# Decoder step with conditioned norms, gated feed-forward, attention and pooling

A Trainium2 kernel in Tile, and a series of changes to it. Each change is traced through the code, then its result is given.

The kernel runs two layers, each a feed-forward part, a mixer (prompt attention, sample attention over caches, window pooling) and a second feed-forward part. Weights arrive as `wraw` tiles on `nc.sync`, are split by ScalarE and VectorE into a high and a low half, and are multiplied on TensorE as high·high, low·high and high·low products summed in PSUM. The modulation values `mods`, but for the first two of layer 0, come from `araw` tiles that `on_tile` loads at set weight tiles and `ada_use` multiplies, four quarters to a group. A build-time clock decides where side tasks (query and key norm, prompts, sample, pooling) are written among the matmuls of the main loop. Tile slots, data dependences and the issue order of each queue do the ordering on the chip.

## The inputs

The reference program's inputs, by name, type and shape:

~~~text
x_prompt: float32 [1, 256, 1024]
x_sample: float32 [8, 1, 1024]
cache_k_g0: float32 [2, 8, 128, 4, 64]
cache_v_g0: float32 [2, 8, 128, 4, 64]
cache_k_g1: float32 [2, 8, 256, 4, 64]
cache_v_g1: float32 [2, 8, 256, 4, 64]
cache_k_g2: float32 [2, 8, 256, 4, 64]
cache_v_g2: float32 [2, 8, 256, 4, 64]
state_pool: float32 [2, 8, 15, 256]
c_prompt: float32 [1, 1024]
c_sample: float32 [8, 1024]
w_ada: float32 [2, 1024, 9216]
b_ada: float32 [2, 9216]
norm_g: float32 [2, 3, 1024]
ffn_w1: float32 [2, 2, 1024, 5632]
ffn_w2: float32 [2, 2, 2816, 1024]
w_in: float32 [2, 1024, 4608]
q_norm_g: float32 [2, 64]
k_norm_g: float32 [2, 64]
w_oa: float32 [2, 768, 1024]
pool_w: float32 [2, 4, 64, 64]
pool_scale: float32 [2, 256]
w_op: float32 [2, 256, 1024]
w_out: float32 [2, 1024, 1024]
~~~

## The kernel

This version passes the check below. Parts that the changes do not touch are left out, as marked.

~~~python
import heapq
from contextlib import ExitStack
import concourse.bass as bass
import concourse.tile as tile
from concourse import mybir
from concourse._compat import with_exitstack
F32 = mybir.dt.float32
F32R = mybir.dt.float32r
I32 = mybir.dt.int32
AF = mybir.ActivationFunctionType
OP = mybir.AluOpType
AX = mybir.AxisListType
PSUM = bass.MemoryType.PSUM
P = 128
D = 1024
KC = 8
FF = 2816
FC = 22
NP = 256
NS = 8
NT = NP + NS
DEPTH = 2
EPS = 1e-6
SEGS = ((0, 32), (32, 16), (48, 4))
PIECES = (([(0, 0, 13)], 0, 13), ([(0, 0, 13)], 13, 13), ([(0, 0, 6), (1, 6, 7)], 26, 13),
          ([(1, 0, 9), (2, 9, 4)], 39, 13))
ADA_BUFS = 7
ADA_LOAD = (set(range(4, 26)) | {36, 40, 53, 54, 55, 56, 57, 60, 61, 62, 63, 64, 77, 79, 81, 83, 85, 87, 89},
            {2, 3, 4, 5, 6, 7, 8, 10, 11, 12, 17, 18, 20, 22, 23, 25, 26, 36, 40, 53, 54, 55, 56})
ADA_USE = ({10: 5, 15: 5, 20: 5, 66: 5}, {9: 5, 15: 5})
ADA_SPAN = (5, 14)
FIRST = ((0, 2), (2, 4), (4, 6), (6, 8))
FIRST_LOADS = (("a", 0), ("w", 0), ("a", 1), ("w", 1), ("a", 2), ("w", 2), ("a", 3), ("w", 3))
FIRST_ORDER = (("warm", 28), ("use", 0, 1), ("warm", 3), ("rms",), ("high", 0), ("high", 1), ("norm", 0), ("low", 0),
               ("low", 2), ("warm", 12), ("use", 1, 1), ("mm", 0, 0), ("low", 1), ("low", 3), ("use", 1, 0), ("high", 2),
               ("norm", 1), ("low", 4), ("high", 3), ("low", 6), ("warm", 8), ("mm", 1, 0), ("use", 2, 1), ("mm", 0, 1),
               ("mm", 1, 1), ("low", 5), ("low", 7), ("use", 2, 0), ("norm", 2), ("warm", 6), ("mm", 2, 0), ("mm", 2, 1),
# ... lines 38 to 40 left out
SLOPES = [2.0 ** (-8.0 * h / 12) for h in range(1, 13)]
C_DIST = 0
C_BO = C_DIST + 256 + 384
C_CNT = C_BO + 36
C_I2 = C_CNT + 2 * 16
C_FM = C_I2 + 64
C_G = C_FM + 2
C_PM = C_G + 16
C_BLK = C_PM + 2
C_NEG = C_BLK + 128
C_SB = C_NEG + 128
C_IW = C_SB + 55
C_LM = C_IW + 2
C_N = C_LM + 1
F_ID = 0
F_C = F_ID + 128
F_N = F_C + KC * 32
R_B = 0
R_G = R_B + DEPTH * 72
R_QG = R_G + DEPTH * 24
R_KG = R_QG + DEPTH
R_PS = R_KG + DEPTH
R_N = R_PS + DEPTH * 2
class Clock:
    LATENCY = 0.35
    def __init__(self):
        self.t, self.n, self.tasks = 0.0, 0, []
        self.free_at = {}
    def free(self, what):
        while self.free_at.get(what, 0.0) > self.t:
            yield min(self.free_at[what] - self.t, 0.3)
    def hold(self, what, eng=None):
        self.free_at[what] = eng.t + self.LATENCY if eng else 1e9
    def spawn(self, gen, delay=0.0):
        self.n += 1
        heapq.heappush(self.tasks, (self.t + delay, self.n, gen))
    def run(self, until):
        while self.tasks and self.tasks[0][0] <= until:
            _, n, gen = heapq.heappop(self.tasks)
            d = next(gen, None)
            if d is not None:
                heapq.heappush(self.tasks, (self.t + d, n, gen))
    def tick(self, dt):
        self.t += dt
        self.run(self.t)
    def drain(self):
        while self.tasks:
            self.t = max(self.t, self.tasks[0][0])
            self.run(self.t)
class Engine:
    def __init__(self, eng, clock, fixed, each):
        self.eng, self.clock, self.fixed, self.each, self.t = eng, clock, fixed, each, 0.0
    def __getattr__(self, name):
        f = getattr(self.eng, name)
        def emit(*a, **k):
            n = 1
            for d in (a[1] if name == "tensor_reduce" else a[0]).shape[1:]:
                n *= d
            self.t = max(self.t, self.clock.t + 0.2) + self.fixed + self.each * n
            return f(*a, **k)
        return emit
    def done(self):
        return max(0.0, self.t - self.clock.t) + Clock.LATENCY
class Weights:
    RAW, HI, LO = 3, 4, 4
    def __init__(self, nc, act, vec, src, raw_pool, hi_pool, lo_pool, on_tile):
        self.nc, self.A, self.V = nc, act, vec
        self.rp, self.hp, self.lp = raw_pool, hi_pool, lo_pool
        self.on_tile, self.bufs = on_tile, self.HI
        self.src, self.n = src, src.shape[0]
        self.raw, self.hi, self.lo = {}, {}, {}
        self.loaded = self.high = self.low = self.seen = 0
    def load_to(self, n):
        while self.loaded < min(n, self.n):
            t = self.rp.tile([P, 16 * 128], F32, name="wraw")
            self.nc.sync.dma_start(t, self.src[self.loaded])
            self.raw[self.loaded] = t
            self.loaded += 1
    def half(self, i):
        return self.raw[i // 2][:, (i % 2) * 1024:(i % 2) * 1024 + 1024]
    def high_to(self, n):
        while self.high < min(n, 2 * self.n):
            i = self.high
            self.load_to(i // 2 + 1)
            self.hi[i] = self.hp.tile([P, 1024], F32R, name="whi", bufs=self.bufs)
            self.A.copy(self.hi[i], self.half(i))
            self.high += 1
    def low_one(self, n):
        j, c = n // 2, n % 2 * 512
        if j not in self.lo:
            self.lo[j] = self.lp.tile([P, 1024], F32R, name="wlo", bufs=self.bufs)
        self.V.tensor_tensor(self.lo[j][:, c:c + 512], self.half(j)[:, c:c + 512],
                                     self.hi[j][:, c:c + 512].bitcast(F32), op=OP.subtract)
    def low_to(self, n):
        while self.low < min(n, 4 * self.n):
            i, c = self.low // 2, self.low % 2 * 512
            self.high_to(i + 1)
            if c == 0:
                self.lo[i] = self.lp.tile([P, 1024], F32R, name="wlo", bufs=self.bufs)
            self.V.tensor_tensor(self.lo[i][:, c:c + 512], self.half(i)[:, c:c + 512],
                                         self.hi[i][:, c:c + 512].bitcast(F32), op=OP.subtract)
            self.low += 1
    def get(self, b, ahead=True):
        t, i = b // 16, b // 8
        if ahead:
            while self.seen <= t:
                self.on_tile(self.seen)
                self.seen += 1
            self.high_to(i + self.HI)
            self.low_to(b // 4 + 2 * self.LO - 2)
            self.load_to(t + self.RAW)
        c = (b % 8) * 128
        return self.hi[i][:, c:c + 128], self.lo[i][:, c:c + 128]
@with_exitstack
def decoder_step_kernel(ctx: ExitStack, tc: tile.TileContext, wts, ada0, ada, xin, first_in, consts_in, sel_in,
# ... lines 156 to 158 left out
    pool = lambda name, bufs, **kw: ctx.enter_context(tc.tile_pool(name=name, bufs=bufs, **kw))
# ... lines 160 to 174 left out
    V = Engine(nc.vector, clock, 0.07, 1.04e-3)
    A = Engine(nc.scalar, clock, 0.15, 0.86e-3)
    G = Engine(nc.gpsimd, clock, 0.15, 2.2e-3)
    fc = cst.tile([P, F_N], F32, name="fc")
    nc.scalar.dma_start(fc, first_in)
    par = cst.tile([P, R_N], F32, name="par")
    nc.sync.dma_start(par, params_in)
    x = cst.tile([P, KC, NT], F32, name="x")
    cc = cst.tile([P, C_N], F32, name="cc")
    hs = cst.tile([P, 12, P], F32R, name="hs")
    ident = fc[:, F_ID:F_ID + 128]
    ones_d = cst.tile([P, P], F32, name="ones_d")
# ... lines 187 to 189 left out
    qg8 = cst.tile([P, DEPTH], F32, name="qg8")
    cst1 = ones_d[:, 0:1]
    acc = cst.tile([P, 288], F32, name="acc")
    G.memset(acc[:, NT:288], 1.0)
    mods = [modp.tile([P, 9, KC, 9], F32, name="mods") for _ in range(DEPTH)]
# ... lines 195 to 197 left out
    def ada_use(n):
        done = []
        for _ in range(min(n, len(ada_raw))):
            (l, k, q), t = ada_raw.pop(0)
            if q == 0:
                if l * 9 + k - 2 in ADA_SPAN:
                    ada_acc["pa"] = ps_ada.tile([P, 256], F32, name="pa")
                else:
                    ada_acc["pa"] = ps_sc.tile([P, 256], F32, name="pa", tag="sc")
            pa = ada_acc["pa"]
            for r in range(2):
                for c in range(4):
                    nc.tensor.matmul(pa[32 * c:32 * c + 32], sc_t[:, 2 * q + r], t[:, r, c],
                                     start=(q + r == 0), stop=(q == 3 and r == 1), tile_position=(0, 32 * c))
            clock.t += 0.93
            if q == 3:
                done.append((l, k, 0, KC, pa))
        return done
    def ada_group(n):
        done = ada_use(n)
        yield 1.0
        for d in done:
            ada_finish(*d)
    def ada_steps(l, k, m0, m1, pa):
        n = m1 - m0
        tt = sml.tile([P, KC, 32], F32, name="tt", bufs=1)
# ... lines 224 to 233 left out
        elif k % 3 == 2:
            V.tensor_scalar(dst, dst, 0.5, None, op0=OP.mult)
    def ada_finish(*args):
        for _ in ada_steps(*args):
            pass
    class Filler:
        def __init__(self, pool_, n):
            self.pool, self.n, self.done = pool_, n, []
            now["fill"] = self
        def load(self):
            if not ada_order:
                return
            a = ada_order.pop(0)
            if -self.n % ADA_BUFS < 2:
                t = adap.tile([P, 2, 4, 256], F32, name="araw", bufs=2)
            else:
                t = self.pool.tile([P, 2, 4, 256], F32, name="araw", tag="ax", bufs=ADA_BUFS - 2)
            self.n -= 1
            l, k, q = a
            nc.sync.dma_start(t, ada[(l * 9 + k) * 4 + q - 8].rearrange("p (k c n) -> p k c n", k=2, c=4))
            ada_raw.append((a, t))
        def use(self, n):
            self.done += ada_use(n)
        def finish(self):
            while self.done:
                ada_finish(*self.done.pop(0))
    now = {}
    copies = []
    for kv in range(2):
        copies.append((og0[kv], cg0[kv]))
        for src, dst in ((cg1, og1), (cg2, og2)):
            for i in range(4):
                copies.append((dst[kv, :, 2 * i:2 * i + 2], src[kv, :, 2 * i:2 * i + 2]))
    copies.append((opool, cpool))
    COPY_AT = ({77, 79, 81}, {25, 27, 29} | set(range(60, 92, 2)))
    def on_tile(t):
        l, u = divmod(t, wts.shape[0] // DEPTH)
        if u in ADA_LOAD[l] and "fill" in now:
            now["fill"].load()
        if u in ADA_USE[l]:
            clock.spawn(ada_group(ADA_USE[l][u]), 2.5)
        if t == 4:
            nc.sync.dma_start(cc, consts_in)
            w = W.raw[t]
            G.tensor_copy(sml.tile([P, 1], F32, name="tab"), w[:, 0:1])
            nc.gpsimd.dma_start(hs, sel_in)
        if u in COPY_AT[l] and copies:
            o, i = copies.pop(0)
            nc.sync.dma_start(o, i)
    W = Weights(nc, A, V, wts, rawp, hip, lop, on_tile)
    def rsqrt(v, y, t, a, side=iter(())):
        V.tensor_scalar(t, v.bitcast(I32), 1, None, op0=OP.logical_shift_right)
        next(side, None)
        V.tensor_scalar(y.bitcast(I32), t, -1.0, 1595932665.0, op0=OP.mult, op1=OP.add)
        next(side, None)
        V.scalar_tensor_tensor(a, y, -0.703952253, y, op0=OP.mult, op1=OP.mult)
        next(side, None)
        V.tensor_tensor(a, a, v, op=OP.mult)
        next(side, None)
        V.scalar_tensor_tensor(y, a, 0.703952253 * 2.38924456, y, op0=OP.add, op1=OP.mult)
        next(side, None)
        V.tensor_tensor(a, y, y, op=OP.mult)
        next(side, None)
        V.tensor_tensor(a, a, v, op=OP.mult)
        next(side, None)
        V.scalar_tensor_tensor(a, a, -10.0 / 3.0, a, op0=OP.add, op1=OP.mult)
        next(side, None)
        V.scalar_tensor_tensor(y, a, 5.0, y, op0=OP.add, op1=OP.mult)
    def sumsq(m):
        if m == 0:
            A.activation(acc[:, 0:NT], x[:, 0], AF.Square)
            return
        sq = sml.tile([P, NT], F32, name="sq", bufs=4)
        A.activation(sq, x[:, m], AF.Square)
        yield 0.0 if m == KC - 1 else A.done()
        V.scalar_tensor_tensor(acc[:, 0:NT], acc[:, 0:NT], EPS * D / P if m == KC - 1 else 0.0, sq,
                                       op0=OP.add, op1=OP.add)
    def rms(side=iter(())):
        ps = ps_oo.tile([P, 288], F32, name="oo")
        nc.tensor.matmul(ps, ones_d, acc, start=True, stop=True)
        vt = sml.tile([P, 9, 32], F32, name="vt", bufs=1)
        next(side, None)
        V.transpose(vt.rearrange("p b r -> p (b r)"), ps)
        return vt
    def rms_rows(vt, side=iter(())):
        y = sml.tile([P, 9], F32, name="ny")
        rsqrt(vt[:, :, 0], y, sml.tile([P, 9], I32, name="nt"), sml.tile([P, 9], F32, name="na"), side)
        rb = sml.tile([P, 9, 32], F32, name="rb", bufs=1)
        rb = rb.rearrange("p b r -> p (b r)")
        V.transpose(rb, y.unsqueeze(2).to_broadcast([P, 9, 32]))
        return rb
    def h_samples(l, i, m0, m1):
        md = mods[l]
        n = m1 - m0
        hs = sml.tile([P, KC, NS], F32, name="hs")[:, 0:n]
# ... lines 329 to 338 left out
    def h_scale(l, i, m, rb, t):
        V.scalar_tensor_tensor(t, x[:, m, 0:NP], mods[l][:, 3 * i + 1, m, 0:1], rb[:, 0:NP],
                                       op0=OP.mult, op1=OP.mult)
    def h_shift(l, i, m, hi, t):
        A.activation(hi[:, m, 0:NP], t, AF.Identity, bias=mods[l][:, 3 * i, m, 0:1])
    def h_low(l, i, m, hi, lo, t):
        V.scalar_tensor_tensor(lo[:, m, 0:NP], t, mods[l][:, 3 * i, m, 0:1],
                                       hi[:, m, 0:NP].bitcast(F32), op0=OP.add, op1=OP.subtract)
    def new_h():
        return hp.tile([P, KC, NT], F32R, name="h_hi"), hp.tile([P, KC, NT], F32R, name="h_lo")
    def norm_mod(l, i, fill):
        fill.use(2)
        smp = h_samples(l, i, 0, KC)
        def before():
            if fill.done:
                yield from ada_steps(*fill.done.pop(0))
            yield
            next(smp)
# ... lines 357 to 359 left out
        ht = adap.tile([P, KC, NP], F32, name="ht", tag="araw", bufs=2)
# ... lines 361 to 374 left out
        return hi, lo
    def block(ps, b, ah, first, ahead=True):
        wh, wl = W.get(b, ahead)
        nc.tensor.matmul(ps, wh, ah, start=first, stop=False)
        nc.tensor.matmul(ps, wl, ah, start=False, stop=False)
        return wh
    def mm(ps, b, ops):
        n = len(ops)
        for k, (ah, al) in enumerate(ops):
            wh = block(ps, b + k, ah, k == 0)
            nc.tensor.matmul(ps, wh, al, start=False, stop=(k == n - 1))
            clock.tick(0.363)
        return b + n
    def mm_late(chunks, ops):
        n = len(ops)
        held = []
        for k, (ah, al) in enumerate(ops):
            for ps, b in chunks:
                held.append((k, ps, block(ps, b + k, ah, k == 0), al))
        for k, ps, wh, al in held:
            nc.tensor.matmul(ps, wh, al, start=False, stop=(k == n - 1))
        clock.tick(0.363 * n * len(chunks))
        return chunks[-1][1] + n
    def act_table(f):
        t = sml.tile([P, 1], F32, name="tab")
        A.activation(t, cst1, f)
    def acc_tile():
        return ps_mm.tile([P, NT], F32, name="mm")
    def residual(l, k, m, ps):
        g = mods[l][:, k, m]
        t = sml.tile([P, NS], F32, name="rs")
# ... lines 406 to 412 left out
    def ffn(l, i, b, h, nxt):
        hh, hl = h
        with tc.tile_pool(name="ffn", bufs=1) as fp:
            ah = fp.tile([P, FC, NT], F32R, name="ah")
            al = fp.tile([P, FC, NT], F32R, name="al")
# ... lines 418 to 426 left out
            def gated(c, pg, pu, s, a):
                A.activation(s, pg, AF.Silu)
                V.tensor_tensor(a, s, pu, op=OP.mult)
                yield min(V.done(), 2.7)
                A.copy(ah[:, c], a)
                yield min(A.done(), 2.7)
                V.tensor_tensor(al[:, c], a, ah[:, c].bitcast(F32), op=OP.subtract)
            for c in range(FC):
                if c < len(ready):
                    pg, pu = ready[c]
                else:
                    pg, pu = acc_tile(), acc_tile()
                if c < len(ready):
                    pass
                elif c == 0:
                    b = mm_late([(pg, b), (pu, b + KC)], ops)
                else:
                    b = mm(pg, b, ops)
                    b = mm(pu, b, ops)
                s = fp.tile([P, NT], F32, name="fsi", tag="ft", bufs=5)
                a = fp.tile([P, NT], F32, name="fa", tag="ft", bufs=5)
# ... lines 448 to 450 left out
            for m in range(KC):
                py = acc_tile()
                b = mm(py, b, ops)
                residual(l, 3 * i + 2, m, py)
                if not nxt:
                    nc.sync.dma_start(yout[:, m], x[:, m])
            if nxt:
                h = norm_mod(*nxt, fill)
        return b, h
    def mixer(l, b, h):
        hh, hl = h
        mp = ctx.enter_context(ExitStack())
        mp_ = mp.enter_context(tc.tile_pool(name="mix", bufs=1))
        ax = ExitStack()
        at = ax.enter_context(tc.tile_pool(name="att", bufs=1))
        hops = [(hh[:, k], hl[:, k]) for k in range(KC)]
        fill = Filler(None, ADA_BUFS)
        tg = mp_.tile([P, 16, NT], F32, name="tg")
        oh = mp_.tile([P, 6, NT], F32R, name="oh")
        ol = mp_.tile([P, 6, NT], F32R, name="ol")
        ph = mp_.tile([P, 2, NT], F32R, name="ph")
        pl = mp_.tile([P, 2, NT], F32R, name="pl")
        rows = at.tile([P, 14, NT], F32, name="rows")
        qn = tg[:, 10:16]
        n16 = 16 + NP
        sqkv = at.tile([P, 9, 64], F32, name="sqkv")
        yq = at.tile([P, NT], F32, name="yq", tag="z")
        def kv_load(src, i):
            _, s0, n = PIECES[i]
            t = at.tile([P, n * 64], F32, name="kv", bufs=3)
            nc.gpsimd.dma_start(t, src[l, :, s0 * 64:(s0 + n) * 64])
            return t
        def qk_chunk(j, ps, ss):
            dst = qn[:, j] if j < 6 else rows[:, j - 6]
            g = qg8[:, l:l + 1] if j < 6 else par[:, R_KG + l:R_KG + l + 1]
            sq = sml.tile([P, NT], F32, name="sq", bufs=4)
            A.activation(sq, ps, AF.Square)
            A.activation(dst, ps, AF.Copy, scale=g)
            st["sq"].append(sq)
            if j % 4 < 3:
                return
            yield A.done()
            i = j // 4
            for c in range(4):
                nc.tensor.matmul(ss[32 * c:32 * c + 32], cc[:, C_BO + 4 - 2 * i:C_BO + 36 - 2 * i], st["sq"].pop(0),
                                 start=(i == 0), stop=(i == 2), tile_position=(0, 32 * c))
            clock.t += 0.5
            if j == 11:
                clock.spawn(qk_norm(ss))
        def qk_norm(ss):
            vt = at.tile([P, 2, NT], F32, name="vq", tag="sw", bufs=2)
            v, t = vt[:, 0], vt[:, 1]
            V.tensor_scalar(v, ss, EPS, None, op0=OP.add)
            rsqrt(v, yq, t.bitcast(I32), t)
            yr = at.tile([P, 2, NT], F32R, name="yr", tag="sw", bufs=2)
            yh, ys = yr[:, 0], yr[:, 1]
            V.tensor_copy(yh, yq)
            V.scalar_tensor_tensor(ys, yh.bitcast(F32), cc[:, C_LM:C_LM + 1], yq, op0=OP.mult, op1=OP.add)
            yield V.done()
            for j0 in range(0, 12, 2):
                yield from clock.free("sc")
                pb = [ps_sc.tile([P, NT], F32, name="sc") for _ in range(2)]
                for e in range(2):
                    nc.tensor.matmul(pb[e], hs[:, j0 + e], ys, start=True, stop=True)
                clock.t += 0.25
                for e in range(2):
                    j = j0 + e
                    dst = qn[:, j] if j < 6 else rows[:, j - 6]
                    V.tensor_tensor(dst, dst, pb[e], op=OP.mult)
                clock.hold("sc", V)
            st["qk"] = True
            start()
        def v_rows():
            va = st["va"] = at.tile([P, 2, 256], F32, name="va")
            vb = st["vb"] = at.tile([P, 4, 2, 128], F32, name="vb")
            for c in range(3):
                yield from clock.free("tr")
                pt = ps_tr.tile([P, 4, 128], F32, name="tr")
                for i in range(4):
                    src = rows[:, 6 + i % 2, i // 2 * 128:i // 2 * 128 + 128] if c == 0 else st["vg"][:, c - 1, i].rearrange("p g k -> p (g k)")
                    nc.tensor.transpose(pt[:, i], src, ident)
                clock.t += 0.65
                A.copy(va.rearrange("p t (h d) -> p (t h) d", h=2) if c == 0 else vb[:, :, c - 1], pt)
                clock.hold("tr", A)
        def sample():
            for src, c0, t in ((qn, 0, 0), (rows, 0, 3), (rows, 6, 6)):
                z = at.tile([P, 3, 4, 2, NS, 2], F32, name="z", tag="z")
                for e in range(2):
                    fm = cc[:, C_FM + e:C_FM + e + 1]
                    for q in range(2):
                        V.tensor_scalar(z[:, :, :, q, :, e],
                                                src[:, c0 + q:c0 + 6:2, NP:NT].unsqueeze(2).to_broadcast([P, 3, 4, NS]),
                                                fm, None, op0=OP.mult)
                yield V.done()
                yield from clock.free("tr")
                pz = ps_tr.tile([P, 3, 64], F32, name="tr")
                for i in range(3):
                    nc.tensor.matmul(pz[:, i], z[:, i].rearrange("p s a b c -> p (s a b c)"),
                                     cc[:, C_I2:C_I2 + 64], start=True, stop=True)
                clock.t += 0.65
                V.tensor_copy(sqkv[:, t:t + 3], pz)
                clock.hold("tr", V)
            s55 = at.tile([P, 55], F32, name="s55")
            for i, (gs, s0, n) in enumerate(PIECES):
                yield from kv_wait()
                kk = kv.pop(0)[0].rearrange("p (s d) -> p s d", d=64)
                for g, a0, n_ in gs:
# ... lines 558 to 562 left out
            sp = at.tile([P, 3, 64], F32, name="sp")
# ... lines 564 to 566 left out
            m1 = at.tile([P, 1], F32, name="m1")
# ... lines 568 to 570 left out
            pt = ps_tr.tile([P, P], F32, name="tr")
            nc.tensor.transpose(pt, m1.to_broadcast([P, P]), ident)
            mb = at.tile([P, P], F32, name="mb", tag="sp")
            V.tensor_tensor(mb, pt, cc[:, C_NEG:C_NEG + 128], op=OP.add)
            nm = at.tile([P, 1], F32, name="nm")
# ... lines 576 to 578 left out
            p55 = at.tile([P, 55], F32, name="p55")
            l1 = at.tile([P, 1], F32, name="l1")
# ... lines 581 to 583 left out
            pt = ps_tr.tile([P, 1], F32, name="tr")
            nc.tensor.matmul(pt, cc[:, C_BLK:C_BLK + 128], l1, start=True, stop=True)
            rl = at.tile([P, 1], F32, name="rl")
# ... lines 587 to 589 left out
            os = at.tile([P, 3, 64], F32, name="os", tag="sp")
            o2 = at.tile([P, 64], F32, name="o2")
# ... lines 592 to 594 left out
            for i, (gs, s0, n) in enumerate(PIECES):
                yield from kv_wait()
                vv = kv.pop(0)[0].rearrange("p (d s) -> p d s", s=n)
                for g, a0, n_ in gs:
# ... lines 599 to 606 left out
            zo = at.tile([P, 3, 2, 64], F32, name="zo", tag="z")
# ... lines 608 to 611 left out
            po = ps_tr.tile([P, 6, NS], F32, name="tr")
# ... lines 613 to 621 left out
        def prompt(t, hp_):
            nk = t + 1
            u = 2 * t + hp_
            while st["scored"] < u or st["ended"] < u - 1:
                yield 0.4
            q0, w0 = t * 128, nk * 128
            w = w0 + 128
            s = at.tile([P, 2, w], F32, name="s", tag="sw", bufs=2)
            by4 = rows[:, 0:6, 0:NP].rearrange("p c (t a j) -> p c a t j", t=2, a=4)
            yield from clock.free("sc")
            sc = [ps_sc.tile([P, w], F32, name="sc") for _ in range(2)]
            for e in range(2):
                r = 64 * e
                nc.tensor.matmul(sc[e][:, 0:w0], qn[r:r + 64, hp_, q0:q0 + 128], rows[r:r + 64, hp_, 0:w0],
                                 start=True, stop=True, tile_position=(r, 0))
            for g in (1, 2):
                for a in range(4):
                    for e in range(2):
                        r, m = 64 * e, 32 * a
                        nc.tensor.matmul(sc[e][m:m + 32, w0 + 64 * g - 64:w0 + 64 * g],
                                         qn[r:r + 64, 2 * g + hp_, q0 + m:q0 + m + 32], by4[r:r + 64, 2 * g + hp_, a],
                                         start=True, stop=True, tile_position=(r, m))
            clock.t += 0.22 * nk + 0.55
            d0 = C_DIST + 256 * t
            for e in range(2):
                V.scalar_tensor_tensor(s[:, e], cc[:, d0:d0 + w], -SLOPES[2 * hp_ + e], sc[e],
                                               op0=OP.mult, op1=OP.add)
            clock.hold("sc", V)
            st["scored"] += 1
            nm = at.tile([P, 2], F32, name="pnm", bufs=2)
            l1 = at.tile([P, 2], F32, name="pl1", bufs=2)
            rl = at.tile([P, 2], F32, name="prl", bufs=2)
            V.tensor_reduce(nm, s, axis=AX.X, op=OP.max, negate=True)
            yield V.done()
            for e in range(2):
                A.activation(s[:, e], s[:, e], AF.Exp, bias=nm[:, e:e + 1], accum_out=l1[:, e:e + 1])
            yield A.done()
            V.reciprocal(rl, l1)
            for e in range(2):
                yield from clock.free("tr")
                pt = ps_tr.tile([P, nk + 1, 128], F32, name="tr")
                for i in range(nk + 1):
                    nc.tensor.transpose(pt[:, i], s[:, e, i * 128:i * 128 + 128], ident)
                clock.t += 0.11 * nk + 0.25
                A.copy(s[:, e], pt.rearrange("p a b -> p (a b)"))
                clock.hold("tr", A)
            yield A.done() + 0.3
            yield from clock.free("oo")
            po = ps_oo.tile([P, 3, 128], F32, name="oo")
            pb = acc_tile()[:, 0:128]
            for a in range(4):
                for g, out in ((0, po[:, 1]), (1, pb)):
                    for e in range(2):
                        r, d = 64 * g, 64 * e
                        nc.tensor.matmul(out[d:d + 64, 32 * a:32 * a + 32], st["vb"][r:r + 64, a, hp_, d:d + 64],
                                         s[r:r + 64, e, w0 + 32 * a:w0 + 32 * a + 32],
                                         start=True, stop=True, tile_position=(r, d))
            for e in range(2):
                nc.tensor.matmul(po[64 * e:64 * e + 64, 2], rl[:, e:e + 1].to_broadcast([P, 64]), ident,
                                 start=True, stop=True, tile_position=(0, 64 * e))
            for kt in range(nk):
                for e in range(2):
                    d = 64 * e
                    nc.tensor.matmul(po[d:d + 64, 0], st["va"][:, kt, hp_ * 128 + d:hp_ * 128 + d + 64],
                                     s[:, e, kt * 128:kt * 128 + 128], start=(kt == 0), stop=(kt == nk - 1),
                                     tile_position=(0, d))
            clock.t += 0.22 * nk + 0.8
            st["ended"] += 1
            of = at.tile([P, 4, 128], F32, name="of", bufs=2)
            A.copy(of[:, 3], po[:, 2])
            clock.hold("oo")
            yield A.done()
            by = of[:, 3].unsqueeze(1)
            V.tensor_tensor(of[:, 0:2], po[:, 0:2], by.to_broadcast([P, 2, 128]), op=OP.mult)
            V.tensor_tensor(of[:, 2], pb, of[:, 3], op=OP.mult)
            clock.hold("oo", V)
            yield V.done()
            dh = oh[:, hp_:6:2, q0:q0 + 128]
            A.copy(dh, of[:, 0:3])
            yield A.done()
            V.tensor_tensor(ol[:, hp_:6:2, q0:q0 + 128], of[:, 0:3], dh.bitcast(F32), op=OP.subtract)
        def pooling():
            sm = at.tile([P, 2, NS], F32, name="sm")
            so = at.tile([P, 2, NT], F32, name="so")
            sa = at.tile([P, 2, 16 + NP], F32, name="sa")
            sb = at.tile([P, 2, 16 + NP], F32, name="sb")
            n = n16
            u = rows[:, 12:14]
            us = u[:, :, NP:NT]
            G.memset(sa[:, :, 0:16], 0.0)
            G.memset(sb[:, :, 0:16], 0.0)
            A.copy(sa[:, :, 16:17], u[:, :, 0:1])
            V.tensor_tensor(sa[:, :, 17:n], u[:, :, 1:NP], u[:, :, 0:NP - 1], op=OP.add)
            yield V.done()
            V.tensor_tensor(sb[:, :, 16:n], sa[:, :, 16:n], sa[:, :, 14:n - 2], op=OP.add)
            yield V.done()
            V.tensor_tensor(sa[:, 1, 16:n], sb[:, 1, 16:n], sb[:, 1, 12:n - 4], op=OP.add)
            V.tensor_tensor(sb[64:, 1, 16:n], sa[64:, 1, 16:n], sa[64:, 1, 8:n - 8], op=OP.add)
            yield V.done()
            for c in range(2):
                for r, src in ((0, sa), (64, sb)):
                    cnt = cc[r:r + 64, C_CNT + c * 16:C_CNT + c * 16 + 16]
                    V.tensor_tensor(src[r:r + 64, c, 16:32], src[r:r + 64, c, 16:32], cnt, op=OP.mult)
                    for t in range(0, NP, 128):
                        by4 = [a.rearrange("p (j a) -> p a j", a=4)
                               for a in (src[r:r + 64, c, 16 + t:144 + t], u[r:r + 64, c, t:t + 128])]
                        V.scalar_tensor_tensor(so[r:r + 64, c, t:t + 128].rearrange("p (a j) -> p a j", a=4),
                                               by4[0], cc[r:r + 64, C_IW + c:C_IW + c + 1], by4[1],
                                               op0=OP.mult, op1=OP.subtract)
                yield V.done()
            for i, w in enumerate((2, 4, 8, 16)):
                r = 64 * (i % 2)
                V.tensor_reduce(sm[r:r + 64, i // 2], st["state"][r:r + 64, i // 2, :, 16 - w:15],
                                        axis=AX.X, op=OP.add)
            V.tensor_tensor(sm, sm, us, op=OP.add)
            V.tensor_tensor(sm, sm, cc[:, C_IW:C_IW + 2].unsqueeze(2).to_broadcast([P, 2, NS]), op=OP.mult)
            V.tensor_tensor(so[:, :, NP:NT], sm, us, op=OP.subtract)
            yield V.done()
            yield from clock.free("sc")
            pp = [ps_sc.tile([P, NT], F32, name="sc") for _ in range(2)]
            for c in range(2):
                nc.tensor.matmul(pp[c], st["pw"][:, c], so[:, c], start=True, stop=True)
            clock.t += 0.9
            clock.hold("sc")
            psc = [par[:, R_PS + l * 2 + c:R_PS + l * 2 + c + 1] for c in range(2)]
            for c in range(2):
                A.activation(ph[:, c], pp[c], AF.Copy, scale=psc[c])
            yield A.done()
            for c in range(2):
                V.scalar_tensor_tensor(pl[:, c], pp[c], psc[c], ph[:, c].bitcast(F32),
                                               op0=OP.mult, op1=OP.subtract)
            clock.hold("sc", V)
            st["pool"] = True
        def start():
            if st.get("qk") and st.get("v"):
                clock.spawn(v_rows())
                clock.spawn(sample())
                for i in range(4):
                    clock.spawn(prompt(i // 2, i % 2))
        st = {"scored": 0, "ended": 0, "sq": []}
        kv = []
        def kv_next():
            n = st["kvn"]
            st["kvn"] += 1
            if n < 2 * len(PIECES):
                kv.append((kv_load(ksamp if n < len(PIECES) else vsamp, n % len(PIECES)), clock.t + 6.0))
            yield
        def kv_wait():
            while not kv or kv[0][1] > clock.t:
                yield 0.3
        st["vg"] = at.tile([P, 2, 4, 2, 64], F32, name="vg")
        st["kvn"] = 0
        st["state"] = at.tile([P, 2, NS, 15], F32, name="state")
        nc.gpsimd.dma_start(st["state"], state[l])
        st["pw"] = at.tile([P, 2, P], F32, name="pw")
        nc.gpsimd.dma_start(st["pw"], poolw_in[l])
        ss = ps_oo.tile([P, NT], F32, name="oo")
        two = [acc_tile(), acc_tile()]
        b = mm_late([(two[0], b), (two[1], b + KC)], hops)
        for j in range(36):
            if j < 2:
                ps = two[j]
            else:
                ps = acc_tile()
                b = mm(ps, b, hops)
            if j in (3, 5, 7):
                clock.spawn(kv_next())
            if j == 26:
                while not st.get("qk"):
                    clock.tick(0.2)
                nc.sync.dma_start(rows_out[l], rows)
            if j == 13:
                act_table(AF.Exp)
# ... lines 795 to 797 left out
            elif j < 20:
                if j < 18:
                    A.copy(rows[:, j - 6], ps)
                    if j > 13:
                        G.tensor_copy(st["vg"][:, j % 2, :, (j - 14) // 2].rearrange("p a (t k) -> p t a k", t=2),
                                      rows[:, j - 6, 0:NP].rearrange("p (t a k) -> p t a k", t=2, a=4))
                else:
                    A.copy(rows[:, j - 6, 0:NP].rearrange("p (t j a) -> p t j a", t=2, a=4),
                           ps[:, 0:NP].rearrange("p (t a j) -> p t j a", t=2, a=4))
                    A.copy(rows[:, j - 6, NP:NT], ps[:, NP:NT])
                if j == 17:
                    st["v"] = True
                    start()
                if j == 19:
                    clock.spawn(pooling(), 0.5)
            else:
                while j == 30 and st["scored"] < 4:
                    clock.tick(0.2)
                A.activation(tg[:, j - 20], ps, AF.Tanh, scale=0.5)
        while not st.get("pool"):
            clock.tick(0.2)
        for m in range(KC):
            pp = acc_tile()
            b = mm(pp, b, [(ph[:, k], pl[:, k]) for k in range(2)])
            V.scalar_tensor_tensor(tg[:, 8 + m], tg[:, 8 + m], 1.0, pp, op0=OP.add, op1=OP.mult)
        clock.drain()
        ax.close()
        with tc.tile_pool(name="out", bufs=1) as op_:
            fill.pool = op_
            mh, ml = new_h()
            def merged(m):
                V.tensor_tensor(tg[:, m], tg[:, m], tg[:, 8 + m], op=OP.add)
                yield V.done()
                A.copy(mh[:, m], tg[:, m])
                yield A.done()
                V.tensor_tensor(ml[:, m], tg[:, m], mh[:, m].bitcast(F32), op=OP.subtract)
            for m in range(KC):
                pa = acc_tile()
# ... lines 836 to 844 left out
            for m in range(KC):
                if m > 1:
                    py.append(acc_tile())
                    b = mm(py[m], b, mops)
                residual(l, 5, m, py[m])
            h = norm_mod(l, 2, fill)
        mp.close()
        return b, h
# ... lines 853 to 855 left out
    if ne > 1:
        early.append((acc_tile(), ps_tr.tile([P, NT], F32, name="tr")))
    if ne > 2:
        early.append(tuple(ps_sc.tile([P, NT], F32, name="sc") for _ in range(2)))
    with tc.tile_pool(name="start", bufs=1) as sp:
        first = {}
        def first_load(j):
            m0, m1 = FIRST[j]
            for k in (1, 0):
                n = KC * 128 * (m1 - m0)
                t = sp.tile([P, n], F32, name="a0", tag=f"a{n}",
                            bufs=2 * sum(m1 - m0 == b - a for a, b in FIRST))
                o = KC * 256 * m0 + (1 - k) * n
                nc.sync.dma_start(t, ada0[:, o:o + n])
                first[j, k] = t.rearrange("p (k c n) -> p k c n", k=KC, c=4)
        def first_use(j, k):
            m0, m1 = FIRST[j]
            pa = ps_ada.tile([P, 32 * (m1 - m0)], F32, name="pa")
            t = first.pop((j, k))
            for r in range(KC):
                for c in range(4):
                    nc.tensor.matmul(pa[32 * c:32 * c + 32], sc_t[:, r], t[:, r, c],
                                     start=(r == 0), stop=(r == KC - 1), tile_position=(0, 32 * c))
            return ada_steps(0, k, m0, m1, pa)
        def first_norm(j):
# ... lines 881 to 885 left out
            ts = [sp.tile([P, NP], F32, name="ht", bufs=4) for m in range(m0, m1)]
# ... lines 887 to 892 left out
        def first_products(j, *tiles):
            for t in tiles:
                for e in range(2):
                    for k in range(*FIRST[j]):
                        ps = early[t][e]
                        wh = block(ps, 16 * t + KC * e + k, hi[:, k], k == 0, False)
                        nc.tensor.matmul(ps, wh, lo[:, k], start=False, stop=(k == KC - 1))
        def first_part(step, i, half):
            pools = W.hp, W.lp
            if half // 2 == 2:
                W.hp, W.lp, W.bufs = sp, sp, 2
            step(i)
            W.hp, W.lp, W.bufs = *pools, W.HI
        def first_high(i):
            first_part(W.high_to, i + 1, i)
        def first_low(n):
            first_part(W.low_one, n, n // 2)
            W.low = n + 1
        def warm(n):
            pw = ps_oo.tile([P, 512], F32, name="oo")
            for _ in range(n):
                nc.tensor.matmul(pw, wr[:, 0:P], wr, start=True, stop=True)
        def first_rms():
            vt = rms()
            steps = first_use(0, 0)
            def side():
                yield
                yield
                yield
                yield from steps
            rows_ = rms_rows(vt, side())
            for _ in steps:
                pass
            return rows_
# ... lines 927 to 935 left out
        wr = sp.tile([P, 512], F32R, name="wr")
# ... lines 937 to 956 left out
def _positions():
    import numpy as np
    return np.arange(NP).reshape(2, 32, 4).transpose(0, 2, 1).reshape(NP)
# ... lines 960 to 1004 left out
def _first(call):
    import numpy as np
    f = np.zeros((P, F_N), np.float32)
    f[:, F_ID:F_ID + 128] = np.eye(P)
    ct = np.zeros((P, KC, 32), np.float32)
    ct[:, :, :9] = call.T.reshape(KC, P, 9).transpose(1, 0, 2)
    f[:, F_C:] = ct.reshape(P, -1)
    return f
def _sample_rows(caches, l):
    import numpy as np
    out = []
    for g, (s0, n) in enumerate(SEGS):
        a = caches[g][l][:, ::(1, 4, 16)[g]]
        a = a.reshape(NS, 4, n, 2, 2, 64).transpose(1, 3, 0, 4, 2, 5)
        out.append(a.reshape(P, n, 64))
    return np.concatenate(out, axis=1)
def kernel(**inputs):
# ... lines 1022 to 1027 left out
    def blocks(w, order):
        k, m = w.shape
        t = w.reshape(k // P, P, m // P, P)
        return t.transpose(*order)
    def tiles(w):
        w = w.reshape(-1, 16, P, P)
        return w.transpose(0, 2, 1, 3).reshape(-1, P, 2048)
# ... lines 1035 to 1057 left out
    par[:, R_QG:R_KG] = np.tile(a["q_norm_g"], (1, 2)).T
    par[:, R_KG:R_PS] = np.tile(a["k_norm_g"], (1, 2)).T
# ... lines 1060 to 1088 left out
    for name, v in ins.items():
        v = np.ascontiguousarray(v)
        arrays[f"in_{name}_dram"] = v
        args.append(nc.dram_tensor(f"in_{name}_dram", v.shape, f32, kind="ExternalInput").ap())
    for name, shape in outs.items():
        args.append(nc.dram_tensor(f"out_{name}_dram", shape, f32, kind="ExternalOutput").ap())
# ... lines 1095 to 1118 left out
~~~

## The check

Each version is built for the chip and then run in the instruction-level simulator with its race detector on. The run must end, and the outputs must be finite and agree with the reference within bounds. A version can fail by a data race (a PSUM bank conflict among them), a semaphore race, a deadlock, NaN or inf, wrong values, a read of memory that it has not written, or a refusal by the build. The simulator fills memory that was never written with NaN and refuses most reads of bytes that still belong to an earlier tile. Tile gives a tile its slot at its first write; tiles of one tag take their slots in the order in which the code first writes them, while other ready work may be reordered; a deadlock over slots is found when the kernel is built.

## Change 1, to the kernel above

~~~diff
--- before.py
+++ after.py
@@ -477,8 +477,8 @@
         yq = at.tile([P, NT], F32, name="yq", tag="z")
         def kv_load(src, i):
             _, s0, n = PIECES[i]
-            t = at.tile([P, n * 64], F32, name="kv", bufs=3)
-            nc.gpsimd.dma_start(t, src[l, :, s0 * 64:(s0 + n) * 64])
+            t = at.tile([P, n * 64], F32, name="kv", bufs=2)
+            nc.sync.dma_start(t, src[l, :, s0 * 64:(s0 + n) * 64])
             return t
         def qk_chunk(j, ps, ss):
             dst = qn[:, j] if j < 6 else rows[:, j - 6]
~~~

The change cuts the `kv` tiles in `kv_load` from three buffers to two and issues their loads from `nc.sync` instead of `nc.gpsimd`. Two things are to be checked: whether each `kv` tile's last read in `sample` precedes the load that takes its slot, and whether the loads spawned at `j in (3, 5, 7)` get slots without holding back `wraw` loads that `sample` depends on.

The `kv` tag has two slots, and the chunk loop spawns `kv_next` after chunks 3, 5 and 7. Loads 0 and 1 fill both slots, so load 2 needs the slot of load 0. Piece 0 is read after `kk = kv.pop(0)[0]` in `sample`, which `start()` spawns only once `st["v"]` is set, at `j == 17`. The load is thus written well ahead of the read that frees its slot.

Chunk `j` uses mixer tile `j // 2`. Load 2 is issued right after chunk 7's matmuls, when `self.load_to(t + self.RAW)` has requested tiles 0–5, enough for chunks 0–11. The kernel runs under `tc.manual_schedule()`, which keeps the written order on each queue, so the `wraw` loads of tiles 7 and 8 stand behind load 2 on `nc.sync`.

Chunks 14–17 need those tiles, and the pass `(rows, 6, 6)` of `sample`, written before piece 0's read, needs chunks 12–17. Load 2 waits for piece 0's read, the read for chunk 17, chunk 17 for tile 8, and tile 8 for load 2.

Verdict: it deadlocks.

Result: the version deadlocked.

~~~text
DeadlockException: Deadlock detected!
Tile kv_3432 (needed by I-3433, InstDMACopy from kernel.py::481) is waiting for a slot of tag 'kv' (without tag= or offset=, a tile's tag is its name) of pool 'att' (bufs=2); all of that tag's slots are held by kv_3286, kv_3360.
If the tiles on a line above must be live at the same time, raise bufs= for their tag or give some of them another tag.
  line 1095, in kernel: with _tile.TileContext(nc) as tc:
~~~

## Change 2, to the kernel above

~~~diff
--- before.py
+++ after.py
@@ -477,8 +477,8 @@
         yq = at.tile([P, NT], F32, name="yq", tag="z")
         def kv_load(src, i):
             _, s0, n = PIECES[i]
-            t = at.tile([P, n * 64], F32, name="kv", bufs=3)
-            nc.gpsimd.dma_start(t, src[l, :, s0 * 64:(s0 + n) * 64])
+            t = at.tile([P, n * 64], F32, name="kv", bufs=2)
+            nc.sync.dma_start(t, src[l, :, s0 * 64:(s0 + n) * 64])
             return t
         def qk_chunk(j, ps, ss):
             dst = qn[:, j] if j < 6 else rows[:, j - 6]
@@ -498,12 +498,11 @@
             if j == 11:
                 clock.spawn(qk_norm(ss))
         def qk_norm(ss):
-            vt = at.tile([P, 2, NT], F32, name="vq", tag="sw", bufs=2)
-            v, t = vt[:, 0], vt[:, 1]
+            v = at.tile([P, NT], F32, name="vq", tag="s", bufs=4)
             V.tensor_scalar(v, ss, EPS, None, op0=OP.add)
-            rsqrt(v, yq, t.bitcast(I32), t)
-            yr = at.tile([P, 2, NT], F32R, name="yr", tag="sw", bufs=2)
-            yh, ys = yr[:, 0], yr[:, 1]
+            t = at.tile([P, NT], I32, name="tq", tag="s", bufs=4)
+            rsqrt(v, yq, t, t.bitcast(F32))
+            yh, ys = [at.tile([P, NT], F32R, name="yr", tag="s", bufs=4) for _ in range(2)]
             V.tensor_copy(yh, yq)
             V.scalar_tensor_tensor(ys, yh.bitcast(F32), cc[:, C_LM:C_LM + 1], yq, op0=OP.mult, op1=OP.add)
             yield V.done()
@@ -665,7 +664,7 @@
                 clock.t += 0.11 * nk + 0.25
                 A.copy(s[:, e], pt.rearrange("p a b -> p (a b)"))
                 clock.hold("tr", A)
-            yield A.done() + 0.3
+            yield A.done()
             yield from clock.free("oo")
             po = ps_oo.tile([P, 3, 128], F32, name="oo")
             pb = acc_tile()[:, 0:128]
@@ -702,8 +701,7 @@
             V.tensor_tensor(ol[:, hp_:6:2, q0:q0 + 128], of[:, 0:3], dh.bitcast(F32), op=OP.subtract)
         def pooling():
             sm = at.tile([P, 2, NS], F32, name="sm")
-            so = at.tile([P, 2, NT], F32, name="so")
-            sa = at.tile([P, 2, 16 + NP], F32, name="sa")
+            sa = at.tile([P, 2, 16 + NT], F32, name="sa")
             sb = at.tile([P, 2, 16 + NP], F32, name="sb")
             n = n16
             u = rows[:, 12:14]
@@ -722,12 +720,9 @@
                 for r, src in ((0, sa), (64, sb)):
                     cnt = cc[r:r + 64, C_CNT + c * 16:C_CNT + c * 16 + 16]
                     V.tensor_tensor(src[r:r + 64, c, 16:32], src[r:r + 64, c, 16:32], cnt, op=OP.mult)
-                    for t in range(0, NP, 128):
-                        by4 = [a.rearrange("p (j a) -> p a j", a=4)
-                               for a in (src[r:r + 64, c, 16 + t:144 + t], u[r:r + 64, c, t:t + 128])]
-                        V.scalar_tensor_tensor(so[r:r + 64, c, t:t + 128].rearrange("p (a j) -> p a j", a=4),
-                                               by4[0], cc[r:r + 64, C_IW + c:C_IW + c + 1], by4[1],
-                                               op0=OP.mult, op1=OP.subtract)
+                    V.scalar_tensor_tensor(sa[r:r + 64, c, 16:n], src[r:r + 64, c, 16:n],
+                                           cc[r:r + 64, C_IW + c:C_IW + c + 1], u[r:r + 64, c, 0:NP],
+                                           op0=OP.mult, op1=OP.subtract)
                 yield V.done()
             for i, w in enumerate((2, 4, 8, 16)):
                 r = 64 * (i % 2)
@@ -735,12 +730,16 @@
                                         axis=AX.X, op=OP.add)
             V.tensor_tensor(sm, sm, us, op=OP.add)
             V.tensor_tensor(sm, sm, cc[:, C_IW:C_IW + 2].unsqueeze(2).to_broadcast([P, 2, NS]), op=OP.mult)
-            V.tensor_tensor(so[:, :, NP:NT], sm, us, op=OP.subtract)
+            V.tensor_tensor(sa[:, :, n:n + NS], sm, us, op=OP.subtract)
             yield V.done()
             yield from clock.free("sc")
             pp = [ps_sc.tile([P, NT], F32, name="sc") for _ in range(2)]
             for c in range(2):
-                nc.tensor.matmul(pp[c], st["pw"][:, c], so[:, c], start=True, stop=True)
+                for t in range(2):
+                    by4 = sa[:, c, 16 + 128 * t:144 + 128 * t].rearrange("p (j a) -> p a j", a=4)
+                    nc.tensor.matmul(pp[c][:, 128 * t:128 * t + 128].rearrange("p (a j) -> p a j", a=4),
+                                     st["pw"][:, c], by4, start=True, stop=True)
+                nc.tensor.matmul(pp[c][:, NP:NT], st["pw"][:, c], sa[:, c, n:n + NS], start=True, stop=True)
             clock.t += 0.9
             clock.hold("sc")
             psc = [par[:, R_PS + l * 2 + c:R_PS + l * 2 + c + 1] for c in range(2)]
@@ -784,7 +783,7 @@
             else:
                 ps = acc_tile()
                 b = mm(ps, b, hops)
-            if j in (3, 5, 7):
+            if j in (3, 5):
                 clock.spawn(kv_next())
             if j == 26:
                 while not st.get("qk"):
~~~

The change moves `kv` loads to `nc.sync` with two buffers and two early loads, gives `qk_norm` four `"s"` tiles, and has `pooling` write into `sa`, reordering columns in its matmuls. Two things are to be checked: whether every `kv` load gets its slot without stopping `wraw` loads its release needs, and whether `sa` holds the right values and `pp` the right column order.

The chunk loop spawns `kv_next` after chunks 3 and 5, and these two loads take the two free `kv` slots. The other six come while `sample` pops pieces, and `sample` starts only after `j == 17`. The `wraw` loads for chunks 0–17 are then already ahead on `nc.sync`. Each of the six is written after the reads that free its slot, so a waiting `kv` load holds back only work written after those reads, such as weights of later chunks. The four `"s"` tiles have four slots. Per partition `att` loses 3328 + 2112 bytes and gains 4224 + 64, so it fits.

The last window sum, `sb[64:, 1]`, is written before the `for c` loop. Rows 0–63 of `sa` are then rewritten in place, and rows 64–127 are overwritten from `sb`. With `n` = 272, the sample columns fill 272–279 of 280. The matmul for `t` reads column 16 + 128t + 4j + a and writes 128t + 32a + j, the a-major order of the chunks. Three `start=True` matmuls share a bank, but per the Trainium skill's page "PSUM — Partial Sum Buffer" that clears bits, not data, and no column is written twice.

Verdict: it passes the check.

Result: the version passed the check.

## Change 3, on top of change 2

~~~diff
--- before.py
+++ after.py
@@ -25,10 +25,11 @@
 PIECES = (([(0, 0, 13)], 0, 13), ([(0, 0, 13)], 13, 13), ([(0, 0, 6), (1, 6, 7)], 26, 13),
           ([(1, 0, 9), (2, 9, 4)], 39, 13))
 ADA_BUFS = 7
-ADA_LOAD = (set(range(4, 26)) | {36, 40, 53, 54, 55, 56, 57, 60, 61, 62, 63, 64, 77, 79, 81, 83, 85, 87, 89},
-            {2, 3, 4, 5, 6, 7, 8, 10, 11, 12, 17, 18, 20, 22, 23, 25, 26, 36, 40, 53, 54, 55, 56})
-ADA_USE = ({10: 5, 15: 5, 20: 5, 66: 5}, {9: 5, 15: 5})
-ADA_SPAN = (5, 14)
+ADA_LOAD = (set(range(4, 26)) | {36, 40, 52, 53, 54, 55, 56, 57, 58, 60, 61, 62, 63, 64, 77, 79, 81, 83, 85, 87, 89},
+            {2, 3, 4, 5, 6, 7, 14, 16, 18, 20, 22, 24, 26, 36, 40, 53, 54, 55, 56, 57})
+ADA_USE = ({10: 5, 15: 5, 20: 5, 66: 5}, {10: 6})
+ADA_MIX = 2
+ADA_SPAN = (5,)
 FIRST = ((0, 2), (2, 4), (4, 6), (6, 8))
 FIRST_LOADS = (("a", 0), ("w", 0), ("a", 1), ("w", 1), ("a", 2), ("w", 2), ("a", 3), ("w", 3))
 FIRST_ORDER = (("warm", 28), ("use", 0, 1), ("warm", 3), ("rms",), ("high", 0), ("high", 1), ("norm", 0), ("low", 0),
@@ -244,7 +245,7 @@
             if not ada_order:
                 return
             a = ada_order.pop(0)
-            if -self.n % ADA_BUFS < 2:
+            if -self.n % ADA_BUFS < 2 or self.n > ADA_BUFS and not self.pool:
                 t = adap.tile([P, 2, 4, 256], F32, name="araw", bufs=2)
             else:
                 t = self.pool.tile([P, 2, 4, 256], F32, name="araw", tag="ax", bufs=ADA_BUFS - 2)
@@ -464,7 +465,7 @@
         ax = ExitStack()
         at = ax.enter_context(tc.tile_pool(name="att", bufs=1))
         hops = [(hh[:, k], hl[:, k]) for k in range(KC)]
-        fill = Filler(None, ADA_BUFS)
+        fill = Filler(None, ADA_MIX + ADA_BUFS)
         tg = mp_.tile([P, 16, NT], F32, name="tg")
         oh = mp_.tile([P, 6, NT], F32R, name="oh")
         ol = mp_.tile([P, 6, NT], F32R, name="ol")
@@ -477,8 +478,8 @@
         yq = at.tile([P, NT], F32, name="yq", tag="z")
         def kv_load(src, i):
             _, s0, n = PIECES[i]
-            t = at.tile([P, n * 64], F32, name="kv", bufs=2)
-            nc.sync.dma_start(t, src[l, :, s0 * 64:(s0 + n) * 64])
+            t = at.tile([P, n * 64], F32, name="kv", bufs=3)
+            nc.gpsimd.dma_start(t, src[l, :, s0 * 64:(s0 + n) * 64])
             return t
         def qk_chunk(j, ps, ss):
             dst = qn[:, j] if j < 6 else rows[:, j - 6]
@@ -498,11 +499,12 @@
             if j == 11:
                 clock.spawn(qk_norm(ss))
         def qk_norm(ss):
-            v = at.tile([P, NT], F32, name="vq", tag="s", bufs=4)
+            vt = at.tile([P, 2, NT], F32, name="vq", tag="sw", bufs=2)
+            v, t = vt[:, 0], vt[:, 1]
             V.tensor_scalar(v, ss, EPS, None, op0=OP.add)
-            t = at.tile([P, NT], I32, name="tq", tag="s", bufs=4)
-            rsqrt(v, yq, t, t.bitcast(F32))
-            yh, ys = [at.tile([P, NT], F32R, name="yr", tag="s", bufs=4) for _ in range(2)]
+            rsqrt(v, yq, t.bitcast(I32), t)
+            yr = at.tile([P, 2, NT], F32R, name="yr", tag="sw", bufs=2)
+            yh, ys = yr[:, 0], yr[:, 1]
             V.tensor_copy(yh, yq)
             V.scalar_tensor_tensor(ys, yh.bitcast(F32), cc[:, C_LM:C_LM + 1], yq, op0=OP.mult, op1=OP.add)
             yield V.done()
@@ -783,7 +785,7 @@
             else:
                 ps = acc_tile()
                 b = mm(ps, b, hops)
-            if j in (3, 5):
+            if j in (3, 5, 7):
                 clock.spawn(kv_next())
             if j == 26:
                 while not st.get("qk"):
@@ -819,10 +821,13 @@
             pp = acc_tile()
             b = mm(pp, b, [(ph[:, k], pl[:, k]) for k in range(2)])
             V.scalar_tensor_tensor(tg[:, 8 + m], tg[:, 8 + m], 1.0, pp, op0=OP.add, op1=OP.mult)
+        done = ada_use(ADA_MIX)
         clock.drain()
         ax.close()
         with tc.tile_pool(name="out", bufs=1) as op_:
             fill.pool = op_
+            for d in done:
+                ada_finish(*d)
             mh, ml = new_h()
             def merged(m):
                 V.tensor_tensor(tg[:, m], tg[:, m], tg[:, 8 + m], op=OP.add)
~~~

The change reschedules the `ada` loads and uses, adds an `ada_use(ADA_MIX)` before the mixer's drain, and restores the earlier `kv` loads and `qk_norm` tiles. Two things are to be checked: whether `pa` of a group left open by that `ada_use` stays intact in `ps_sc` until its last matmul, and whether `ADA_LOAD` loads every entry of `ada_order` before its `mods` are read.

A group's four quarters share one `pa`, a `sc` tile unless the group is 5. Before the second mixer the sets list 43 + 13 = 56 loads, 14 whole groups, so `ada_use(ADA_MIX)` there opens group 14 with q 0 and 1 in `ps_sc`. The mixer's other `sc` tiles are already written: `st["scored"]` reaches 4 before chunk 30 is evacuated, and `st["pool"]` is awaited before the pool loop. That `pa` stays intact for q 2 and 3.

`mods` holds nine values of k for each of two layers, and `first_use` covers k 0 and 1 of layer 0. The other 16 groups need 64 quarters. `ADA_LOAD[0]` has 22 + 9 + 5 + 7 = 43 entries and `ADA_LOAD[1]` has 6 + 7 + 7 = 20, and each entry pops one quarter. That is 63.

The index `(l * 9 + k) * 4 + q - 8` reaches 63 at l 1, k 8, q 3, which stays unloaded. `done.append` needs `q == 3`, so `ada_finish` never fills k 8 of `mods[1]`. The last `residual(l, 3 * i + 2, m, py)` reads `mods[l][:, k, m]` with k 8, memory that was never written.

Verdict: it reads memory that it has not written, or goes out of bounds.

Result: the version read memory that it had not written, or went out of bounds.

~~~text
RuntimeError: Attempt to read data for sbuf tensor mods_110 (id: 15) accessed memory that's uninitialized
~~~

## Change 4, on top of change 2

~~~diff
--- before.py
+++ after.py
@@ -25,10 +25,11 @@
 PIECES = (([(0, 0, 13)], 0, 13), ([(0, 0, 13)], 13, 13), ([(0, 0, 6), (1, 6, 7)], 26, 13),
           ([(1, 0, 9), (2, 9, 4)], 39, 13))
 ADA_BUFS = 7
-ADA_LOAD = (set(range(4, 26)) | {36, 40, 53, 54, 55, 56, 57, 60, 61, 62, 63, 64, 77, 79, 81, 83, 85, 87, 89},
-            {2, 3, 4, 5, 6, 7, 8, 10, 11, 12, 17, 18, 20, 22, 23, 25, 26, 36, 40, 53, 54, 55, 56})
-ADA_USE = ({10: 5, 15: 5, 20: 5, 66: 5}, {9: 5, 15: 5})
-ADA_SPAN = (5, 14)
+ADA_LOAD = (set(range(4, 26)) | {36, 40, 52, 53, 54, 55, 56, 57, 60, 61, 62, 63, 64, 77, 79, 81, 83, 85, 87, 89},
+            {2, 3, 4, 5, 6, 7, 14, 16, 18, 20, 22, 24, 26, 36, 40, 52, 53, 54, 55, 56, 57})
+ADA_USE = ({10: 5, 15: 5, 20: 5, 66: 5}, {10: 6})
+ADA_MIX = 2
+ADA_SPAN = (5,)
 FIRST = ((0, 2), (2, 4), (4, 6), (6, 8))
 FIRST_LOADS = (("a", 0), ("w", 0), ("a", 1), ("w", 1), ("a", 2), ("w", 2), ("a", 3), ("w", 3))
 FIRST_ORDER = (("warm", 28), ("use", 0, 1), ("warm", 3), ("rms",), ("high", 0), ("high", 1), ("norm", 0), ("low", 0),
@@ -244,7 +245,7 @@
             if not ada_order:
                 return
             a = ada_order.pop(0)
-            if -self.n % ADA_BUFS < 2:
+            if -self.n % ADA_BUFS < 2 or self.n > ADA_BUFS and not self.pool:
                 t = adap.tile([P, 2, 4, 256], F32, name="araw", bufs=2)
             else:
                 t = self.pool.tile([P, 2, 4, 256], F32, name="araw", tag="ax", bufs=ADA_BUFS - 2)
@@ -269,7 +270,8 @@
     def on_tile(t):
         l, u = divmod(t, wts.shape[0] // DEPTH)
         if u in ADA_LOAD[l] and "fill" in now:
-            now["fill"].load()
+            for _ in range(2 if (l, u) == (0, 53) else 1):
+                now["fill"].load()
         if u in ADA_USE[l]:
             clock.spawn(ada_group(ADA_USE[l][u]), 2.5)
         if t == 4:
@@ -464,7 +466,7 @@
         ax = ExitStack()
         at = ax.enter_context(tc.tile_pool(name="att", bufs=1))
         hops = [(hh[:, k], hl[:, k]) for k in range(KC)]
-        fill = Filler(None, ADA_BUFS)
+        fill = Filler(None, ADA_MIX + ADA_BUFS)
         tg = mp_.tile([P, 16, NT], F32, name="tg")
         oh = mp_.tile([P, 6, NT], F32R, name="oh")
         ol = mp_.tile([P, 6, NT], F32R, name="ol")
@@ -477,8 +479,8 @@
         yq = at.tile([P, NT], F32, name="yq", tag="z")
         def kv_load(src, i):
             _, s0, n = PIECES[i]
-            t = at.tile([P, n * 64], F32, name="kv", bufs=2)
-            nc.sync.dma_start(t, src[l, :, s0 * 64:(s0 + n) * 64])
+            t = at.tile([P, n * 64], F32, name="kv", bufs=3)
+            nc.gpsimd.dma_start(t, src[l, :, s0 * 64:(s0 + n) * 64])
             return t
         def qk_chunk(j, ps, ss):
             dst = qn[:, j] if j < 6 else rows[:, j - 6]
@@ -498,11 +500,12 @@
             if j == 11:
                 clock.spawn(qk_norm(ss))
         def qk_norm(ss):
-            v = at.tile([P, NT], F32, name="vq", tag="s", bufs=4)
+            vt = at.tile([P, 2, NT], F32, name="vq", tag="sw", bufs=2)
+            v, t = vt[:, 0], vt[:, 1]
             V.tensor_scalar(v, ss, EPS, None, op0=OP.add)
-            t = at.tile([P, NT], I32, name="tq", tag="s", bufs=4)
-            rsqrt(v, yq, t, t.bitcast(F32))
-            yh, ys = [at.tile([P, NT], F32R, name="yr", tag="s", bufs=4) for _ in range(2)]
+            rsqrt(v, yq, t.bitcast(I32), t)
+            yr = at.tile([P, 2, NT], F32R, name="yr", tag="sw", bufs=2)
+            yh, ys = yr[:, 0], yr[:, 1]
             V.tensor_copy(yh, yq)
             V.scalar_tensor_tensor(ys, yh.bitcast(F32), cc[:, C_LM:C_LM + 1], yq, op0=OP.mult, op1=OP.add)
             yield V.done()
@@ -783,7 +786,7 @@
             else:
                 ps = acc_tile()
                 b = mm(ps, b, hops)
-            if j in (3, 5):
+            if j in (3, 5, 7):
                 clock.spawn(kv_next())
             if j == 26:
                 while not st.get("qk"):
@@ -819,10 +822,13 @@
             pp = acc_tile()
             b = mm(pp, b, [(ph[:, k], pl[:, k]) for k in range(2)])
             V.scalar_tensor_tensor(tg[:, 8 + m], tg[:, 8 + m], 1.0, pp, op0=OP.add, op1=OP.mult)
+        done = ada_use(ADA_MIX)
         clock.drain()
         ax.close()
         with tc.tile_pool(name="out", bufs=1) as op_:
             fill.pool = op_
+            for d in done:
+                ada_finish(*d)
             mh, ml = new_h()
             def merged(m):
                 V.tensor_tensor(tg[:, m], tg[:, m], tg[:, 8 + m], op=OP.add)
~~~

The change reschedules the `ada` loads with a double load at `(0, 53)`, adds `ada_use(ADA_MIX)` before the mixer's drain, and restores the earlier `kv` loads and `qk_norm` tiles. Two things are to be checked: whether each mixer's loads match what `ada_use(ADA_MIX)` and `norm_mod` consume, with `fill.pool` set when needed, and whether `pa` in `ps_sc` survives while its group is open.

The first mixer lists nine loads: u 36, 40, 52, twice 53, and 54–57, and `fill` counts 9 down to 1. Counts 9 and 8 come while `self.pool` is `None` and go to `adap`. The chunk and pool loops take 288 + 16 blocks, 19 tiles from u 33, so u 52 falls inside `out`, after `ada_use(ADA_MIX)` has read both tiles and `fill.pool = op_` is set. Counts 7 and 6 reuse the two `adap` slots, and 5 to 1 take the five `ax` slots. Seven tiles remain for `norm_mod`, which runs inside the `with`. The second mixer has eight loads, two for `ada_use` and six for `norm_mod`. The total is 22 + 9 + 12 + 13 + 8 = 64, four quarters for each of 16 groups.

Group 5, open across the first mixer, lies in `ps_ada`. Before the second mixer 56 quarters make 14 whole groups, so `ada_use(ADA_MIX)` opens group 14 in `ps_sc`. Both `st["scored"]` = 4 and `st["pool"]` are awaited earlier, so `clock.drain()` writes no further `sc` tile, and `fill.use(2)` adds q 2 and 3 to an intact `pa`.

Verdict: it passes the check.

Result: the version passed the check.

## Change 5, on top of change 2

~~~diff
--- before.py
+++ after.py
@@ -477,8 +477,8 @@
         yq = at.tile([P, NT], F32, name="yq", tag="z")
         def kv_load(src, i):
             _, s0, n = PIECES[i]
-            t = at.tile([P, n * 64], F32, name="kv", bufs=2)
-            nc.sync.dma_start(t, src[l, :, s0 * 64:(s0 + n) * 64])
+            t = at.tile([P, n * 64], F32, name="kv", bufs=3)
+            nc.gpsimd.dma_start(t, src[l, :, s0 * 64:(s0 + n) * 64])
             return t
         def qk_chunk(j, ps, ss):
             dst = qn[:, j] if j < 6 else rows[:, j - 6]
@@ -498,11 +498,12 @@
             if j == 11:
                 clock.spawn(qk_norm(ss))
         def qk_norm(ss):
-            v = at.tile([P, NT], F32, name="vq", tag="s", bufs=4)
+            vt = at.tile([P, 2, NT], F32, name="vq", tag="sw", bufs=2)
+            v, t = vt[:, 0], vt[:, 1]
             V.tensor_scalar(v, ss, EPS, None, op0=OP.add)
-            t = at.tile([P, NT], I32, name="tq", tag="s", bufs=4)
-            rsqrt(v, yq, t, t.bitcast(F32))
-            yh, ys = [at.tile([P, NT], F32R, name="yr", tag="s", bufs=4) for _ in range(2)]
+            rsqrt(v, yq, t.bitcast(I32), t)
+            yr = at.tile([P, 2, NT], F32R, name="yr", tag="sw", bufs=2)
+            yh, ys = yr[:, 0], yr[:, 1]
             V.tensor_copy(yh, yq)
             V.scalar_tensor_tensor(ys, yh.bitcast(F32), cc[:, C_LM:C_LM + 1], yq, op0=OP.mult, op1=OP.add)
             yield V.done()
@@ -664,7 +665,7 @@
                 clock.t += 0.11 * nk + 0.25
                 A.copy(s[:, e], pt.rearrange("p a b -> p (a b)"))
                 clock.hold("tr", A)
-            yield A.done()
+            yield A.done() + 0.3
             yield from clock.free("oo")
             po = ps_oo.tile([P, 3, 128], F32, name="oo")
             pb = acc_tile()[:, 0:128]
@@ -783,7 +784,7 @@
             else:
                 ps = acc_tile()
                 b = mm(ps, b, hops)
-            if j in (3, 5):
+            if j in (3, 5, 7):
                 clock.spawn(kv_next())
             if j == 26:
                 while not st.get("qk"):
~~~

The change restores three `kv` buffers on `nc.gpsimd` with three early loads, the `"sw"` tiles in `qk_norm` and the longer wait in `prompt`, keeping the `pooling` that writes into `sa`. Two things are to be checked: whether the `"sw"` slots of `vq` and `yr` are released before `prompt` needs them, and whether `kv` loads on `nc.gpsimd` never block work their slots depend on.

`qk_norm` writes `vq` and then `yr`, the first two tiles of the two-slot tag `"sw"`. `vq` is last read in `rsqrt`, and `yr` by the `hs` matmuls of the last `j0`. Both come before `st["qk"] = True`, and `start()` spawns `prompt` only after it. Prompts 0 and 1 take those slots. Prompt 2 waits until `st["ended"]` is 1 and prompt 3 until it is 2, and `st["ended"] += 1` follows the last matmul that reads `s`. Each release is written before the next tenant.

The loop spawns three `kv` loads, after chunks 3, 5 and 7, into three free slots. The other five come while `sample` pops pieces, after `j == 17`. The four `G.tensor_copy` calls into `vg`, at chunks 14–17, are then already ahead on `nc.gpsimd`, `wraw` loads run on `nc.sync`, and each of the five is written after the reads that free its slot, so no `kv` wait stands before what those reads need.

`att` drops four 1056-byte `"s"` tiles and adds one 3328-byte `kv` tile, while `s` already sets the size of `"sw"`. The pool is 896 bytes smaller per partition than in the version it starts from, and it fits.

Verdict: it passes the check.

Result: the version passed the check.
